# Doubling-level products of the per-head triangular inverse: order of the two matmul groups and their completion counts

A Trainium2 kernel in raw Bass, reviewed for correctness before it was run.

## The reference

~~~python
import math
import jax, jax.numpy as jnp
from jax import lax
import numpy as np
D_MODEL = 1024
BATCH = 1
SEQ = 256
DEPTH = 2
GRID_W = 64
CTX_LEN = 256
N_HEADS = 16
N_KV_HEADS = 4
HEAD_DIM = 64
GROUP = N_HEADS // N_KV_HEADS
ROPE_THETA = 10000.0
Q_BLOCK = 128
CONV_WIDTH = 3
SC_WIDTH = D_MODEL
DN_HEADS = 8
DN_DIM = 128
DN_CHUNK = 64
D_FF = 2816
N_BRANCH = 3
N_SUB = 3
EPS = 1e-6
ATT_Q = N_HEADS * HEAD_DIM
ATT_KV = N_KV_HEADS * HEAD_DIM
DN_W = DN_HEADS * DN_DIM
BRANCH_W = ATT_Q
SPLIT_SIZES = (ATT_Q, ATT_KV, ATT_KV, SC_WIDTH, SC_WIDTH, SC_WIDTH, 3 * DN_W, DN_W, DN_HEADS, DN_HEADS, DN_HEADS, DN_HEADS, N_BRANCH * D_MODEL)
D_IN_PROJ = ATT_Q + 2 * ATT_KV + 3 * SC_WIDTH + 4 * DN_W + 4 * DN_HEADS + N_BRANCH * D_MODEL
kernel_name = 'hybrid_dit_gqa_shortconv_gdn_macaron'
def _rmsnorm(x, g):
    xf = x.astype(jnp.float32)
    y = xf * lax.rsqrt(jnp.mean(xf * xf, axis=-1, keepdims=True) + EPS)
    return (y * g.astype(jnp.float32)).astype(x.dtype)
def _l2norm(x):
    return x * lax.rsqrt(jnp.sum(x * x, axis=-1, keepdims=True) + EPS)
def _adaln(cond, w, b):
    return (jax.nn.silu(cond) @ w + b).reshape(cond.shape[0], 3 * N_SUB, D_MODEL)
def _modulate(x, g, mod, j):
    return _rmsnorm(x, g) * (1 + mod[:, 3 * j + 1, None]) + mod[:, 3 * j, None]
def _ffn_half(h, mod, j, g, w1, w3, w2):
    u = _modulate(h, g, mod, j)
    return h + 0.5 * mod[:, 3 * j + 2, None] * ((jax.nn.silu(u @ w1) * (u @ w3)) @ w2)
def _split_cols(z):
    return jnp.split(z, [int(s) for s in np.cumsum(SPLIT_SIZES)[:-1]], axis=-1)
def _dwconv(x, w):
    p = w.shape[0] // 2
    return lax.conv_general_dilated(x, w[:, None, :].astype(x.dtype), window_strides=(1,), padding=[(p, p)],
                                    dimension_numbers=('NWC', 'WIO', 'NWC'), feature_group_count=x.shape[-1])
def _rope_2d(rows):
    row = jnp.repeat(jnp.arange(rows, dtype=jnp.float32), GRID_W)
    col = jnp.tile(jnp.arange(GRID_W, dtype=jnp.float32), rows)
    n_freq = HEAD_DIM // 4
    inv = ROPE_THETA ** (-jnp.arange(n_freq, dtype=jnp.float32) / n_freq)
    ang = jnp.concatenate([row[:, None] * inv, col[:, None] * inv], axis=-1)
    return jnp.cos(ang), jnp.sin(ang)
def _apply_rope(x, cos, sin):
    c = cos[None, :, None, :].astype(x.dtype)
    s = sin[None, :, None, :].astype(x.dtype)
    x1, x2 = jnp.split(x, 2, axis=-1)
    return jnp.concatenate([x1 * c - x2 * s, x1 * s + x2 * c], axis=-1)
def _att_qkv(p, q_norm_g, k_norm_g):
    B, T = p[0].shape[:2]
    q = _rmsnorm(p[0].reshape(B, T, N_HEADS, HEAD_DIM), q_norm_g)
    k = _rmsnorm(p[1].reshape(B, T, N_KV_HEADS, HEAD_DIM), k_norm_g)
    v = p[2].reshape(B, T, N_KV_HEADS, HEAD_DIM)
    return q, k, v
def _group(q):
    B, T = q.shape[:2]
    return q.reshape(B, T, N_KV_HEADS, GROUP, HEAD_DIM)
def _attend(q, k, v):
    s = jnp.einsum('bqhgd,bkhd->bhgqk', q * HEAD_DIM ** -0.5, k).astype(jnp.float32)
    p = jax.nn.softmax(s, axis=-1).astype(v.dtype)
    return jnp.einsum('bhgqk,bkhd->bqhgd', p, v)
def _attention_blocked(q, k, v):
    B, T = q.shape[:2]
    nb = T // Q_BLOCK
    qb = jnp.moveaxis(_group(q).reshape(B, nb, Q_BLOCK, N_KV_HEADS, GROUP, HEAD_DIM), 1, 0)
    ob = lax.map(lambda qi: _attend(qi, k, v), qb)
    return jnp.moveaxis(ob, 0, 1).reshape(B, T, ATT_Q)
def _short_conv(p, w):
    return p[3] * _dwconv(p[4] * p[5], w)
def _gated_delta_chunked(q, k, v, g, beta, s0):
    B, T, H, Dk = q.shape
    Dv = v.shape[-1]
    nc = T // DN_CHUNK
    def chunks(t):
        t = t.reshape((B, nc, DN_CHUNK, H) + t.shape[3:])
        return jnp.moveaxis(t, (1, 3), (0, 2))
    qc = chunks(q) * Dk ** -0.5
    kc, vc, bc = chunks(k), chunks(v), chunks(beta)
    gc = jnp.cumsum(chunks(g), axis=-1)
    idx = jnp.arange(DN_CHUNK)
    incl = idx[:, None] >= idx[None, :]
    strict = idx[:, None] > idx[None, :]
    diff = gc[..., :, None] - gc[..., None, :]
    decay_mat = jnp.where(incl, jnp.exp(jnp.where(incl, diff, 0.0)), 0.0)
    kb = kc * bc[..., None]
    a_mat = jnp.where(strict, jnp.einsum('nbhid,nbhjd->nbhij', kb, kc) * decay_mat, 0.0)
    rhs = jnp.concatenate([vc * bc[..., None], kb * jnp.exp(gc)[..., None]], axis=-1)
    sol = lax.linalg.triangular_solve(a_mat, rhs, left_side=True, lower=True, unit_diagonal=True)
    u, w = sol[..., :Dv], sol[..., Dv:]
    attn_intra = jnp.einsum('nbhid,nbhjd->nbhij', qc, kc) * decay_mat
    def step(s, inp):
        q_i, k_i, u_i, w_i, g_i, a_i = inp
        v_new = u_i - jnp.einsum('bhcd,bhde->bhce', w_i, s)
        o = jnp.einsum('bhcd,bhde->bhce', q_i * jnp.exp(g_i)[..., None], s) + jnp.einsum('bhij,bhje->bhie', a_i, v_new)
        g_last = g_i[..., -1:]
        s = s * jnp.exp(g_last)[..., None] + jnp.einsum('bhcd,bhce->bhde', k_i * jnp.exp(g_last - g_i)[..., None], v_new)
        return s, o
    s_fin, o = lax.scan(step, s0, (qc, kc, u, w, gc, attn_intra))
    return jnp.moveaxis(o, (0, 2), (1, 3)).reshape(B, T, H, Dv), s_fin
def _dn_inputs(p, dn_conv):
    y = jax.nn.silu(_dwconv(p[6], dn_conv)).astype(jnp.float32)
    B, T = y.shape[:2]
    q, k, v = [t.reshape(B, T, DN_HEADS, DN_DIM) for t in jnp.split(y, 3, axis=-1)]
    return (_l2norm(q), _l2norm(k), v) + tuple(t.astype(jnp.float32) for t in p[8:12])
def _dn_bidirectional(pl, pc, dn_a_log, dn_dt_bias):
    B = pl[0].shape[0]
    o_lat, o_ctx = None, None
    for d in range(2):
        def prep(p):
            g = -jnp.exp(dn_a_log[d].astype(jnp.float32)) * jax.nn.softplus(p[3 + d] + dn_dt_bias[d].astype(jnp.float32))
            beta = jax.nn.sigmoid(p[5 + d])
            ins = (p[0], p[1], p[2], g, beta)
            return tuple(jnp.flip(t, axis=1) for t in ins) if d == 1 else ins
        s0 = jnp.zeros((B, DN_HEADS, DN_DIM, DN_DIM), jnp.float32)
        oc, sc = _gated_delta_chunked(*prep(pc), s0)
        ol, _ = _gated_delta_chunked(*prep(pl), sc)
        if d == 1:
            oc, ol = jnp.flip(oc, axis=1), jnp.flip(ol, axis=1)
        o_lat = ol if o_lat is None else o_lat + ol
        o_ctx = oc if o_ctx is None else o_ctx + oc
    return o_lat, o_ctx
def _dn_output(o, gate, g):
    B, T = o.shape[:2]
    y = _rmsnorm(o, g) * jax.nn.silu(gate.astype(jnp.float32).reshape(B, T, DN_HEADS, DN_DIM))
    return y.reshape(B, T, DN_W).astype(gate.dtype)
def _merge(att, conv, dn, gz, w_br, w_out):
    gates = jax.nn.sigmoid(gz)
    m = (gates[..., :D_MODEL] * (att @ w_br[0])
         + gates[..., D_MODEL:2 * D_MODEL] * (conv @ w_br[1])
         + gates[..., 2 * D_MODEL:] * (dn @ w_br[2]))
    return m @ w_out
def _token_mixer(u, uc, cos, sin, w_in, b_in, q_norm_g, k_norm_g, sc_conv, dn_conv, dn_a_log, dn_dt_bias,
                 dn_norm_g, w_br, w_out, with_ctx_out):
    pl = _split_cols(u @ w_in + b_in)
    pc = _split_cols(uc @ w_in + b_in)
    ql, kl, vl = _att_qkv(pl, q_norm_g, k_norm_g)
    qc, kc, vc = _att_qkv(pc, q_norm_g, k_norm_g)
    ql, kl = _apply_rope(ql, cos, sin), _apply_rope(kl, cos, sin)
    k_all = jnp.concatenate([kc, kl], axis=1)
    v_all = jnp.concatenate([vc, vl], axis=1)
    att_l = _attention_blocked(ql, k_all, v_all)
    conv_l = _short_conv(pl, sc_conv)
    dn_l, dn_c = _dn_bidirectional(_dn_inputs(pl, dn_conv), _dn_inputs(pc, dn_conv), dn_a_log, dn_dt_bias)
    out_l = _merge(att_l, conv_l, _dn_output(dn_l, pl[7], dn_norm_g), pl[12], w_br, w_out)
    if not with_ctx_out:
        return out_l, None
    B, Lc = uc.shape[:2]
    att_c = _attend(_group(qc), kc, vc).reshape(B, Lc, ATT_Q)
    conv_c = _short_conv(pc, sc_conv)
    out_c = _merge(att_c, conv_c, _dn_output(dn_c, pc[7], dn_norm_g), pc[12], w_br, w_out)
    return out_l, out_c
def setup_inputs(seed: int = 0) -> dict:
    key = jax.random.key(seed)
    ks = jax.random.split(key, 24)
    f32 = jnp.float32
    D = D_MODEL
    def nrm(k, shape, scale):
        return jax.random.normal(k, shape, f32) * scale
    dt = jnp.exp(jax.random.uniform(ks[17], (DEPTH, 2, DN_HEADS), f32, math.log(1e-3), math.log(1e-1)))
    return {
        'x': nrm(ks[0], (BATCH, SEQ, D), 1.0),
        'c': nrm(ks[1], (BATCH, D), 1.0),
        'ctx': nrm(ks[2], (BATCH, CTX_LEN, D), 1.0),
        'c_ctx': nrm(ks[3], (D,), 1.0),
        'w_ada': nrm(ks[4], (DEPTH, D, 3 * N_SUB * D), 0.5 * D ** -0.5),
        'b_ada': nrm(ks[5], (DEPTH, 3 * N_SUB * D), 0.02),
        'norm_g': 1.0 + nrm(ks[6], (DEPTH, N_SUB, D), 0.05),
        'ffn_w1': nrm(ks[7], (DEPTH, 2, D, D_FF), D ** -0.5),
        'ffn_w3': nrm(ks[8], (DEPTH, 2, D, D_FF), D ** -0.5),
        'ffn_w2': nrm(ks[9], (DEPTH, 2, D_FF, D), D_FF ** -0.5),
        'w_in': nrm(ks[10], (DEPTH, D, D_IN_PROJ), D ** -0.5),
        'b_in': nrm(ks[11], (DEPTH, D_IN_PROJ), 0.02),
        'q_norm_g': 1.0 + nrm(ks[12], (DEPTH, HEAD_DIM), 0.05),
        'k_norm_g': 1.0 + nrm(ks[13], (DEPTH, HEAD_DIM), 0.05),
        'sc_conv': nrm(ks[14], (DEPTH, CONV_WIDTH, SC_WIDTH), CONV_WIDTH ** -0.5),
        'dn_conv': nrm(ks[15], (DEPTH, CONV_WIDTH, 3 * DN_W), CONV_WIDTH ** -0.5),
        'dn_a_log': jnp.log(jax.random.uniform(ks[16], (DEPTH, 2, DN_HEADS), f32, 1.0, 16.0)),
        'dn_dt_bias': dt + jnp.log(-jnp.expm1(-dt)),
        'dn_norm_g': 1.0 + nrm(ks[18], (DEPTH, DN_DIM), 0.05),
        'w_br': nrm(ks[19], (DEPTH, N_BRANCH, BRANCH_W, D), BRANCH_W ** -0.5),
        'w_out': nrm(ks[20], (DEPTH, D, D), D ** -0.5),
        'final_norm_g': 1.0 + nrm(ks[21], (D,), 0.05),
    }
def reference(x, c, ctx, c_ctx, w_ada, b_ada, norm_g, ffn_w1, ffn_w3, ffn_w2, w_in, b_in, q_norm_g, k_norm_g,
              sc_conv, dn_conv, dn_a_log, dn_dt_bias, dn_norm_g, w_br, w_out, final_norm_g):
    n = x.shape[1]
    rows = n // GRID_W
    cos, sin = _rope_2d(rows)
    h, hc = x, ctx
    c_ctx_b = c_ctx[None]
    for l in range(DEPTH):
        last = l == DEPTH - 1
        ml = _adaln(c, w_ada[l], b_ada[l])
        mc = _adaln(c_ctx_b, w_ada[l], b_ada[l])
        h = _ffn_half(h, ml, 0, norm_g[l, 0], ffn_w1[l, 0], ffn_w3[l, 0], ffn_w2[l, 0])
        hc = _ffn_half(hc, mc, 0, norm_g[l, 0], ffn_w1[l, 0], ffn_w3[l, 0], ffn_w2[l, 0])
        u = _modulate(h, norm_g[l, 1], ml, 1)
        uc = _modulate(hc, norm_g[l, 1], mc, 1)
        o, oc = _token_mixer(u, uc, cos, sin, w_in[l], b_in[l], q_norm_g[l], k_norm_g[l], sc_conv[l], dn_conv[l],
                             dn_a_log[l], dn_dt_bias[l], dn_norm_g[l], w_br[l], w_out[l], not last)
        h = h + ml[:, 5, None] * o
        h = _ffn_half(h, ml, 2, norm_g[l, 2], ffn_w1[l, 1], ffn_w3[l, 1], ffn_w2[l, 1])
        if not last:
            hc = hc + mc[:, 5, None] * oc
            hc = _ffn_half(hc, mc, 2, norm_g[l, 2], ffn_w1[l, 1], ffn_w3[l, 1], ffn_w2[l, 1])
    return _rmsnorm(h, final_norm_g)
_drawn_inputs = setup_inputs
def setup_inputs(seed=0):
    import zlib
    import numpy as np
    out = dict(_drawn_inputs(seed))
    spreads = {}
    factors = {'ctx': 2.742, 'b_in': 4.514, 'q_norm_g': 8.0, 'k_norm_g': 8.0, 'dn_norm_g': 7.252}
    for name, (base, spread) in spreads.items():
        noise = np.random.default_rng([zlib.crc32(name.encode()), seed]).standard_normal(out[name].shape)
        drawn = base * np.exp(spread * noise) if base else spread * noise
        out[name] = __import__('jax').numpy.asarray(drawn.astype(out[name].dtype))
    for name, factor in factors.items():
        out[name] = (out[name] * factor).astype(out[name].dtype)
    return out
~~~

## The kernel before

This version passed the check below.

Parts that the change does not touch are left out, as marked.

~~~python
from contextlib import ExitStack, contextmanager
import numpy as np
import concourse.bass as bass
from concourse import mybir
D = 1024
KT = D // 128
SEQ, CTX = 256, 256
T = CTX + SEQ
TC = T // 128
DEPTH = 2
HD = 64
NH, NKV = 16, 4
DNH = 8
DFF = 2816
FT = DFF // 128
EPS = 1e-6
NEG = -1.0e30
PIECES = (8, 8, 6)
assert sum(PIECES) == FT
OQ, OK, OV = 0, 1024, 1280
O3, O4, O5 = 1536, 2560, 3584
ODN, OG, OAB, OGZ = 4608, 7680, 8704, 8736
D_IN = 11808
V_KV = 0
V_Q = 4
V_QG, V_KG = 12, 13
V_HEAD = 14
HV = 13
V_CONV = V_HEAD + DNH * HV
CV = 6
V_GZ = V_CONV + KT * CV
V_NG = V_GZ + 24
V_DNG = V_NG + 24
NVL = V_DNG + 1
V_FG = 2 * NVL
V_C = V_FG + KT
V_ADA = V_C + 2 * KT
NV = V_ADA + 2 * 72
C_ID, C_OFF, C_ONE, C_SEL = 0, 128, 256, 384
C_FIRST = 388
C_BLK, C_PERM = 388, 516
C_LV = 644
C_NM = C_LV + 7 * 128
C_CUM = C_NM + 256
C_COS, C_SIN = C_CUM + 256, C_CUM + 512
C_S4 = C_CUM + 768
NC = C_S4 + 32
R_AB, R_DT, R_AL = 0, 32, 48
NR = 64
HB_G, HB_GC, HB_NEG, HB_BETA, HB_KD, HB_TOT = range(6)
HBN = 48
MODS = 72
LEADS = 4
# ... lines 54 to 98 left out
def build(nc, stream, h_in, vecs_in, rows_in, wab_in, consts_in, cond_in, gcd, out):
    f32, f32r, f16 = mybir.dt.float32, mybir.dt.float32r, mybir.dt.float16
    ALU, ACT, AX = mybir.AluOpType, mybir.ActivationFunctionType, mybir.AxisListType
    ds = bass.ds
    P = plan()
    NB = P["blocks"]
    ctx = ExitStack()
    with ctx:
        def sb(name, shape, dt=f32):
            return ctx.enter_context(nc.sbuf_tensor(name, shape, dt))
        def sem(name):
            return ctx.enter_context(nc.semaphore(name))
# ... lines 111 to 144 left out
        bank = [ctx.enter_context(nc.psum_tensor(f"bank{i}", [128, 512], f32)) for i in range(8)]
# ... lines 146 to 160 left out
        SM = m[:, 2048:3072]
# ... lines 162 to 183 left out
        DT = m[:, 0:1024].rearrange("p (d t) -> p d t", d=2)
        Qt = m[:, 1024:2048].rearrange("p (d t) -> p d t", d=2)
        eo = Qt
        AT = m[:, 2048:3072].rearrange("p (d t) -> p d t", d=2)
        IT = m[:, 3072:4096].rearrange("p (d t) -> p d t", d=2)
        eg = gcr
        X, XT, Sm = (scr_r[:, k, :].rearrange("p (d t) -> p d t", d=2) for k in range(3))
        level = adaw[:, :, :].rearrange("p s n -> p (s n)")[:, 512:2048].bitcast(f16)
        ATh, QTh, Pm = (level[:, 1024 * k:1024 * k + 1024].rearrange("p (d t) -> p d t", d=2) for k in range(3))
        vraw = AT
        kept = adaw[:, :, :].rearrange("p s (a t) -> p (s a) t", a=2)
# ... lines 195 to 202 left out
        PT = gcr
# ... lines 204 to 230 left out
        E = {n: sem(n) for n in (
            "hv_ready", "hb_ready", "hgc_ready", "tap_ready", "conv_ready", "silu_ready", "hsq_ready", "low_square",
            "l2_sum", "l2_rstd", "kn_ready", "qn_ready", "k_turned", "v_turned", "ktok_ready", "vtok_ready",
            "gram", "kq_sum", "kq_ready", "gs_ready", "dm_ready", "dt_ready", "eg_ready", "qt_ready", "it_ready",
            "at_ready", "atr_ready", "a_turned", "l_ready", "pm_ready", "q_sum", "qi_sum", "qtr_ready",
            "x_ready", "xt_ready", "lx_sum", "sm_ready", "x2_sum", "x2_ready", "xf_sum", "xf_ready",
            "ks_sum", "r_ready", "y_sum", "vn_ready", "vd_ready", "vn1_ready", "vd1_ready", "ds_sum", "s_ready", "o_sum", "osq_ready",
            "on_sum", "on_rstd", "eo_ready", "on_ready", "bh_ready", "head_ready")}
        dve_step, act_step = sem("dve_step"), sem("act_step")
        A = {n: sem(n) for n in (
            "a_x", "a_sq", "a_sum", "a_rstd", "a_norm", "a_swap", "a_done", "a_vx", "a_vturn", "a_vtok",
            "s_sum", "s_max", "s_exp", "s_scaled", "s_turned", "s_pt", "s_pv", "att_hi", "att_low", "gate_raw")}
        C = {n: sem(n) for n in ("c_vec", "c_p4", "c_out", "c_hi", "br_gate", "mh_ready", "mx_ready")}
# ... lines 244 to 282 left out
        FIRST = ([(t, j) for j0 in (0, 2) for t in range(4) for j in (j0, j0 + 1)],
                 [(t, j) for t in range(4, KT) for j in (0, 1)], [(t, 2) for t in range(4, KT)], [(t, 3) for t in range(4, KT)])
        HALF_FIRST = [*((t, j) for t in range(KT) for j in range(3)), *((t, 3) for t in range(KT))]
        OPENING = ((0, 0), (0, 1), (1, 0), (1, 1), (0, 2), (1, 2), (2, 0), (2, 1), (2, 2), (0, 3), (1, 3), (2, 3),
# ... lines 287 to 432 left out
        def _(act):
# ... lines 434 to 613 left out
            def prep_tap(l, b, n):
# ... lines 615 to 622 left out
                y, p = (v.rearrange("p (s t) -> p s t", s=2)[:, a:2, :] for v in (x, bank[n][:, :]))
                for lo, hi, e in ((1, CTX - 1, 9), (0, 1, 0), (CTX - 1, CTX, 6)):
                    last = act.activation(y[:, :, lo:hi], p[:, :, lo:hi], ACT.Identity, scale=hv[:, 5 + 3 * j:6 + 3 * j],
                                          bias=hx[:, e + j:e + j + 1])
                last.then_inc(E["tap_ready"], 1)
# ... lines 628 to 685 left out
                        act.wait_ge(E["hgc_ready"], f + 1)
                    for c in range(TC):
                        s = slice(128 * c, 128 * c + 128)
                        last = act.activation(DT[:, d, s], DT[:, d, s], ACT.Exp, bias=hgc[:, 4 * d + c:4 * d + c + 1])
                    last.then_inc(E["dt_ready"], 1)
            def state_decays(l, b):
                c0 = CTX if l == DEPTH - 1 else 0
                for d in range(2):
                    act.activation(eg[:, d, c0:T], eg[:, d, c0:T], ACT.Exp).then_inc(E["eg_ready"], 1)
            def output_and_front(l, b, output, front):
                c0 = CTX if l == DEPTH - 1 else 0
                o, f = l * DNH + b - 1, l * DNH + b
                def low_a(d):
                    act.wait_ge(E["at_ready"], 2 * f + d + 1)
                    act.activation(ATh[:, d, :], AT[:, d, :], ACT.Copy).then_inc(E["atr_ready"], 1)
                if output:
                    act.wait_ge(E["o_sum"], o + 1)
                    act.activation(eo[:, 0, c0:T], bank[6][:, c0:T], ACT.Square).then_inc(E["osq_ready"], 1)
                if front:
                    act.wait_ge(E["v_turned"], f + 1)
                    act.activation(vtok, bank[2][:, :], ACT.Copy).then_inc(E["vtok_ready"], 1)
                    act.wait_ge(E["k_turned"], f + 1)
                    act.activation(ktok, bank[5][:, :], ACT.Copy).then_inc(E["ktok_ready"], 1)
                if output:
                    act.wait_ge(E["on_sum"], o + 1)
                    rsqrt(eo[:, 1, c0:T], bank[7][:, c0:T], 128, E["on_rstd"])
                if front:
                    act.wait_ge(E["kq_sum"], f + 1)
                    act.activation(KQs[:, c0:T], bank[3][:, c0:T], ACT.Copy).then_inc(E["kq_ready"], 1)
                    low_a(0)
                    low_a(1)
                    if output:
                        split(P[("head", l)][0] + b + 2, 0)
                    silu_table()
                if output:
                    have(act, E["on_ready"], o + 1)
                    act.activation(bh[:, ds(b - 1, 1), c0:T].rearrange("p a t -> p (a t)"), gate[:, c0:T],
                                   ACT.Copy).then_inc(E["bh_ready"], 1)
            def head(l, b, follow):
                c0 = CTX if l == DEPTH - 1 else 0
                B0, G0 = P[("head", l)]
                B = B0 + b
                o = l * DNH + b - 1
                for v in range(7):
                    for d in range(2):
                        if v < 6:
                            act.wait_ge(E["q_sum"], 14 * o + 2 * v + d + 1)
                            act.activation(QTh[:, d, :], bank[4 + d][:, :], ACT.Copy).then_inc(E["qtr_ready"], 1)
                        else:
                            act.wait_ge(E["qi_sum"], 2 * o + d + 1)
                            act.activation(X[:, d, :], bank[7 - d][:, :], ACT.Copy, scale=-1.0).then_inc(E["x_ready"], 1)
                        at = 2 * v + d
                        if follow and at == 1:
                            prep_tap(l, b, 0)
                        if follow and at == 3:
                            load_rows(l, b)
                            prep_tap(l, b, 1)
                        if not follow and at in (1, 2):
                            key_in(l, at - 1)
                        if at == 6:
                            have(act, E["head_ready"], o)
                            act.activation(gate[:, c0:T], gpre[:, c0:T], ACT.Silu)
                        if not follow and at == 10:
                            value_in(l, 0)
                        if follow and at == 7:
                            prep_silu(l, b, 0)
                        if follow and at == 9:
                            prep_tap(l, b, 2)
                        if follow and at == 10:
                            prep_silu(l, b, 1)
                        if not follow and at == 11:
                            split(B + 1, 1)
                        if not follow and at == 12:
                            split(B + 1, 2)
                if follow:
                    prep_silu(l, b, 2)
                    log_exp()
                    prep_log(l, b)
                for d in range(2):
                    act.wait_ge(E["x2_sum"], 2 * o + d + 1)
                    act.activation(X[:, d, :], bank[7 - d][:, :], ACT.Copy, scale=-1.0).then_inc(E["x2_ready"], 1)
                if follow:
                    prep_rsqrt(l, b)
                    scan_step(o, 0)
                    decays(l, b)
                    scan_step(o, 1)
                    split(B + 1, 1)
                    gate_in(l, b)
                    split(B + 1, 2)
                    scan_step(o, 2)
                    split(B + 1, 3)
                    state_decays(l, b)
                    scan_step(o, 3)
# ... lines 779 to 836 left out
            def raw_gates(l):
                B, _ = P[("gates", l)]
# ... lines 839 to 845 left out
            def first_gates(l):
                B, G = P[("gates", l)]
# ... lines 848 to 860 left out
            def branch(l, r):
                B0, G0 = P[("br", l, r)]
                c0 = CTX if l == DEPTH - 1 else 0
                def step(i, last=False):
                    B = B0 + i
# ... lines 866 to 894 left out
            def attention(l):
                c0 = CTX if l == DEPTH - 1 else 0
                L = l * NVL
                na = 10 * l + 2
                log_exp()
                for j in range(8):
                    B = P[("q", l)][0] + j // 4
# ... lines 902 to 912 left out
                N = len(pairs)
# ... lines 914 to 976 left out
            def conv(l):
                B0, G0 = P[("conv", l)]
                c0 = CTX if l == DEPTH - 1 else 0
                with steps.loop(0, 2, 0) as i:
                    B = B0 + 3 * i
# ... lines 982 to 1041 left out
        def _(dve):
# ... lines 1043 to 1377 left out
            def output_and_front(l, b, output, front):
# ... lines 1379 to 1384 left out
                        last = stt(out=AT[:, d, s], in0=Gs[:, s], scalar=hb[:, hcol(HB_BETA, d, c)], in1=DT[:, d, s],
                                   op0=ALU.mult, op1=ALU.mult)
                    last.then_inc(E["at_ready"], 1)
                def first_level(d):
                    dve.wait_ge(E["a_turned"], 2 * f + d + 1)
                    dve.tensor_tensor(c4d(lmat[:, d, :]), c4d(bank[7 if d == 0 else 2][:, :]), bc(ident, TC, 128),
                                      ALU.add).then_inc(E["l_ready"], 1)
                    dve.wait_ge(E["l_ready"], 2 * f + d + 1)
                    dve.tensor_tensor(c4d(Pm[:, d, :]), c4d(lmat[:, d, :]), bc(cst[:, C_LV:C_LV + 128], TC, 128),
                                      ALU.mult).then_inc(E["pm_ready"], 1)
                if front:
                    if output:
                        dve.wait_ge(E["vn_ready"], TC * o + TC)
                        dve.wait_ge(E["vn1_ready"], TC * o + TC)
                    dve.tensor_copy(hb[:, :], tab[:, ds(b, 1), :].rearrange("p a n -> p (a n)")).then_inc(E["hb_ready"], 1)
                    k_norm(l, b)
                    q_norm(l, b)
                    if output:
                        dve.wait_ge(lo_ready, 4 * (P[("head", l)][0] + b + 1) + 3)
                        split(P[("head", l)][0] + b + 1, 3)
                if front:
                    dve.wait_ge(E["gram"], f + 1)
                    dve.tensor_tensor(c4d(Gs), c4d(bank[4][:, :]), bc(cst[:, C_OFF:C_OFF + 128], TC, 128), ALU.mult).then_inc(E["gs_ready"], 1)
                    dve.wait_ge(E["gs_ready"], f + 1)
                    dve.wait_ge(E["hb_ready"], f + 1)
                    low_a(0)
                    low_a(1)
                if output:
                    dve.wait_ge(E["on_rstd"], o + 1)
                    stt(out=eo[:, 0, c0:T], in0=bank[6][:, c0:T], scalar=vec[:, l * NVL + V_DNG:l * NVL + V_DNG + 1],
                        in1=eo[:, 1, c0:T], op0=ALU.mult, op1=ALU.mult).then_inc(E["eo_ready"], 1)
                if front:
                    first_level(0)
                    first_level(1)
                if output:
                    have(dve, E["eo_ready"], o + 1)
                    dve.tensor_tensor(gate[:, c0:T], gate[:, c0:T], eo[:, 0, c0:T], ALU.mult).then_inc(E["on_ready"], 1)
            def head(l, b, follow):
                B = P[("head", l)][0] + b
                o = l * DNH + b - 1
                if follow:
                    prep_vec(l, b)
                    prep_decay(l, b)
                for v in range(1, 7):
                    mask = bc(cst[:, C_LV + 128 * v:C_LV + 128 * v + 128], TC, 128)
                    for d in range(2):
                        dve.wait_ge(E["q_sum"], 14 * o + 2 * (v - 1) + d + 1)
                        dve.tensor_tensor(c4d(Pm[:, d, :]), c4d(bank[7 - d][:, :]), mask, ALU.mult).then_inc(E["pm_ready"], 1)
                        at = 2 * (v - 1) + d
                        if follow and at in (2, 6, 10):
                            prep_conv(l, b, at // 4, second=False)
                        if follow and at in (4, 8, 11):
                            prep_conv(l, b, (at - 1) // 4 if at == 11 else at // 4 - 1, first=False)
                for d in range(2):
                    dve.wait_ge(E["q_sum"], 14 * o + 12 + d + 1)
                    dve.tensor_tensor(c4d(XT[:, d, :]), bc(ident, TC, 128), c4d(bank[4 + d][:, :]), ALU.subtract).then_inc(E["xt_ready"], 1)
                    if not follow and d == 0:
                        dve.wait_ge(lo_ready, 4 * (B + 1) + 1)
                        split(B + 1, 1)
                for d in range(2):
                    dve.wait_ge(E["lx_sum"], 2 * o + d + 1)
                    dve.tensor_tensor(c4d(Sm[:, d, :]), c4d(bank[4 + d][:, :]), bc(ident, TC, 128), ALU.subtract).then_inc(E["sm_ready"], 1)
                if not follow:
                    split(B + 1, 2)
                for d in range(2):
                    dve.wait_ge(E["xf_sum"], 2 * o + d + 1)
                    dve.tensor_tensor(XTf[:, d, :], XT[:, d, :].bitcast(f32), bank[7 - d][:, :], ALU.subtract).then_inc(E["xf_ready"], 1)
                dve.wait_ge(E["it_ready"], 2 * o + 2)
                for s in range(TC):
                    for d in range(2):
                        c = chunk(d, s)
                        if s:
                            dve.wait_ge(E["ks_sum"], 6 * o + 2 * (s - 1) + d + 1)
                            stt(out=Rr[:, d, :], in0=bank[4 + d][:, 0:128], scalar=hb[:, hcol(HB_NEG, d, c)],
                                in1=vtok[:, 128 * c:128 * c + 128], op0=ALU.mult, op1=ALU.add).then_inc(E["r_ready"], 1)
                    c = chunk(0, s)
                    dve.wait_ge(E["y_sum"], 8 * o + 2 * s + 1)
                    if s < TC - 1:
                        dve.tensor_scalar(vd[:, 0, :], bank[4][:, 128:256], hb[:, hcol(HB_KD, 0, c)], None,
                                          ALU.mult).then_inc(E["vd_ready"], 1)
                    dve.tensor_scalar(vn[:, 0, :], bank[4][:, 128:256], hb[:, hcol(HB_BETA, 0, c)], None,
                                      ALU.mult).then_inc(E["vn_ready"], 1)
                    if s < TC - 1:
                        for d in range(2):
                            c = chunk(d, s)
                            dve.wait_ge(E["ds_sum"], 6 * o + 2 * s + d + 1)
                            if s == 0:
                                dve.tensor_copy(St[:, 0, d, :], state_bank(d, follow)).then_inc(E["s_ready"], 1)
                            else:
                                dve.wait_ge(E["s_ready"], 6 * o + 2 * (s - 1) + d + 1)
                                stt(out=St[:, s % 2, d, :], in0=St[:, (s - 1) % 2, d, :], scalar=hb[:, hcol(HB_TOT, d, c)],
                                    in1=state_bank(d, follow), op0=ALU.mult, op1=ALU.add).then_inc(E["s_ready"], 1)
                if not follow:
                    split(B + 1, 3)
                    if l == DEPTH - 1:
                        split(B + 2, 0)
                        split(B + 2, 1)
                output_and_front(l, b, True, follow)
            HSTEPS = 3
            def heads(l):
                B0 = P[("head", l)][0]
# ... lines 1486 to 1516 left out
            def branch(l, r):
# ... lines 1518 to 1520 left out
                def step(i, last=False):
                    B = B0 + i
# ... lines 1523 to 1571 left out
            def attention(l):
                c0 = CTX if l == DEPTH - 1 else 0
                L = l * NVL
# ... lines 1575 to 1579 left out
                N = len(pairs)
# ... lines 1581 to 1638 left out
            def conv(l):
# ... lines 1640 to 1646 left out
                with steps.loop(0, 2, 4 * 4 - 2) as i:
                    B = B0 + 3 * i
# ... lines 1649 to 1730 left out
        def _(pe):
            mm = pe.matmul
            def paired(B, j, x, kts, ready, lo, hi):
                if lo == 0:
                    pe.wait_ge(lo_ready, 4 * B + j + 1)
                for t in range(lo // 3, hi // 3):
                    w = slice(128 * t, 128 * t + 128)
                    if ready is not None:
# ... lines 1739 to 1742 left out
                    if t < kts - 1:
                        mm(bank[j][:, CTX:T], wlo[:, j, w], x[:, t, CTX:T], start=False, stop=False)
                if hi == 3 * kts:
                    last.then_inc(panel_done, 1)
            def panel(B, j, xh, xl, c0, kts=KT, ready=None, lo=0, hi=None, to=None, c1=T, done=panel_done, pair=None):
                hi = 3 * kts if hi is None else hi
                if pair is not None:
                    paired(B, j, pair, kts, ready, lo, hi)
                    return
                if lo == 0:
                    pe.wait_ge(lo_ready, 4 * B + j + 1)
                w = lambda t, a: a[:, j, 128 * t:128 * t + 128]
                for n in range(lo, hi):
                    t, r = n // 3, n % 3
                    if ready is not None and r == 0:
                        pe.wait_ge(ready[0], ready[1] + t + 1)
                    a, x = ((whi, xh), (whi, xl), (wlo, xh))[r]
                    last = mm(bank[j if to is None else to][:, c0:c1], w(t, a), x[:, t, c0:c1], start=n == 0, stop=n == 3 * kts - 1)
                if hi == 3 * kts and done is not None:
                    last.then_inc(done, 1)
            def keep_busy(n, b=4):
# ... lines 1764 to 1803 left out
            def first_down(B, G, c0, kts, tile):
                pair_free(G, 0)
                for t in range(kts):
                    for j in range(2):
                        panel(B, j, bh, bl, c0, kts=kts, ready=(hid_ready, tile) if j == 0 else None, lo=3 * t, hi=3 * t + 3,
                              pair=bh if c0 else None)
            def last_products(B0, G0, n, xh, xl, c0, kts=KT, ready=None, tile=None):
                for i in range(2):
                    for j in range(4):
# ... lines 1813 to 1817 left out
                        if halved(n) and (i, j) == (1, 3):
                            panel(B0 + 1, 3, xh, xl, 0, kts=kts, c1=CTX, done=half_done)
                            panel(B0 + 1, 3, xh, xl, CTX, kts=kts, hi=9, to=5)
                            sums_half(n, 0)
                            panel(B0 + 1, 3, xh, xl, CTX, kts=kts, lo=9, to=5)
                            keep_busy(3 if n == 2 else 4)
                            return
# ... lines 1825 to 1830 left out
            def first_panels(B, G, c0s, n, order):
                for t, j in order:
                    if t == 0:
                        pair_free(G, j)
                    panel(B, j, uh, ul, c0s[j], ready=(u_ready, 8 * n + 8 * extra(n)) if j == 0 else None, lo=3 * t, hi=3 * t + 3,
                          pair=uh if c0s[j] else None)
            def half_panels(B, G, n, k, order):
                a, b = half(k)
                for t, j in order:
                    if t == 0:
                        pair_free(G, j)
                    panel(B, j, uh, ul, a, c1=b, ready=(u_ready, 8 * n + 8 * extra(n) + 8 * k), lo=3 * t, hi=3 * t + 3,
                          done=panel_done if k else None)
            def ffn(l, f, n):
                c0 = CTX if l == DEPTH - 1 and f == 1 else 0
                tile0 = (2 * l + f) * FT
                for p, tiles in enumerate(PIECES):
                    B0, G0 = P[("up", l, f, p)]
                    def step(i, first):
                        B, G = B0 + i, G0 + i
# ... lines 1851 to 1905 left out
            def projections(l, b, issued, follow):
                B0, G0 = P[("head", l)]
                c0 = CTX if l == DEPTH - 1 else 0
                B, G = B0 + b, G0 + b
                at_ = [issued]
                def project(n):
                    n = n if follow else min(n, 192 - at_[0])
                    while n:
# ... lines 1914 to 1918 left out
                        all_tokens = nxt == 0 if not follow else j in (0, 2) or (nxt == 1 and isinstance(b, int) and b == DNH - 1)
                        panel(B + nxt, j, uh, ul, 0 if all_tokens else c0, lo=at, hi=at + k)
                        at_[0] += k
                        n -= k
                return project
            def output_and_front(l, b, output, front, project):
                B0, G0 = P[("head", l)]
                c0 = CTX if l == DEPTH - 1 else 0
                cs = [c for c in range(TC) if 128 * c >= c0]
                sl = lambda c: slice(128 * c, 128 * c + 128)
                o, f = l * DNH + b - 1, l * DNH + b
                fill = (4, 9, 7) if output else (8, 10, 6)
                if front:
# ... lines 1932 to 1934 left out
                    for c in range(TC):
                        last = mm(bank[4][:, sl(c)], qkv[:, 1, sl(c)], qkv[:, 1, sl(c)], start=True, stop=True)
                    last.then_inc(E["gram"], 1)
                if output:
# ... lines 1939 to 1941 left out
                    return
                pe.wait_ge(E["silu_ready"], 3 * f + 3)
                for c in range(TC):
                    last = pe.transpose(bank[2][:, sl(c)], qkv[:, 2, sl(c)], ident)
                last.then_inc(E["v_turned"], 1)
                for c in range(TC):
                    last = pe.transpose(bank[5][:, sl(c)], qkv[:, 1, sl(c)], ident)
                last.then_inc(E["k_turned"], 1)
                project(fill[0])
                pe.wait_ge(E["qn_ready"], f + 1)
                have(pe, pair_done[1], G0 + b + 1)
                for c in cs:
                    last = mm(bank[3][:, sl(c)], qkv[:, 1, sl(c)], qkv[:, 0, sl(c)], start=True, stop=True)
                last.then_inc(E["kq_sum"], 1)
                project(fill[1])
                if not output:
                    keep_busy(4 if l else 3, 7)
                for d in range(2):
                    pe.wait_ge(E["at_ready"], 2 * f + d + 1)
                    if d == 0 and output:
                        pe.wait_ge(E["on_rstd"], o + 1)
                    if d == 1:
                        pe.wait_ge(E["vtok_ready"], f + 1)
                    for c in range(TC):
                        last = pe.transpose(bank[7 if d == 0 else 2][:, sl(c)], AT[:, d, sl(c)], ident)
                    last.then_inc(E["a_turned"], 1)
                    project(fill[2])
            def head(l, b, follow):
                c0 = CTX if l == DEPTH - 1 else 0
                project = projections(l, b, 48, follow)
                o = l * DNH + b - 1
                cs = [c for c in range(TC) if 128 * c >= c0]
                sl = lambda c: slice(128 * c, 128 * c + 128)
                def level(v, d):
                    pe.wait_ge(E["pm_ready"], 14 * o + 2 * v + d + 1)
                    q, qt = bank[7 - d], bank[4 + d]
                    if v == 0:
                        pe.wait_ge(E["atr_ready"], 2 * o + d + 1)
                        x = ATh
                    else:
                        pe.wait_ge(E["qtr_ready"], 12 * o + 2 * (v - 1) + d + 1)
                        x = QTh
                    blk = 1 << v
                    lo, hi = (0, 128) if v == 0 else (blk, 128) if d == 0 else (0, 128 - blk)
                    changed = lambda ap: ap.rearrange("p (n w s) -> p n w s", w=2, s=blk)[:, :, d, :] if v else ap
                    for c in range(TC):
                        mm(qt[:, 128 * c + lo:128 * c + hi], Pm[:, d, sl(c)], x[:, d, 128 * c + lo:128 * c + hi],
                           start=v == 0 and c == 0, stop=False, skip_group_check=True)
                    for c in range(TC):
                        last = mm(changed(q[:, sl(c)]), x[:, d, sl(c)], changed(Pm[:, d, sl(c)]), start=v == 0 and c == 0, stop=False,
                                  skip_group_check=True)
                    last.then_inc(E["q_sum"], 1)
                    if v == 6:
                        mm(q[:, :], nidr[:, :], bc(idr[:, :], TC, 128), start=False, stop=False,
                           skip_group_check=True).then_inc(E["qi_sum"], 1)
                for v in range(7):
                    fill = 3
                    if v == 0:
                        pe.wait_ge(E["gs_ready"], o + 1)
                    level(v, 0)
                    if v == 0:
                        pe.wait_ge(E["l_ready"], 2 * o + 2)
                        pe.wait_ge(E["kq_ready"], o + 1)
                    project(fill)
                    if v == 0:
                        pe.wait_ge(E["ktok_ready"], o + 1)
                        have(pe, E["eo_ready"], o)
                    level(v, 1)
                    project(fill)
                    if follow and v == 6:
                        square_sum(l, b, 0)
                for d in range(2):
                    pe.wait_ge(E["xt_ready"], 2 * o + d + 1)
                    for c in range(TC):
                        last = mm(bank[4 + d][:, sl(c)], lmat[:, d, sl(c)], XT[:, d, sl(c)].bitcast(f32), start=True, stop=True)
                    last.then_inc(E["lx_sum"], 1)
                project(3)
                if follow:
                    square_sum(l, b, 1)
                for d in range(2):
                    pe.wait_ge(E["x_ready"], 2 * o + d + 1)
                    pe.wait_ge(E["sm_ready"], 2 * o + d + 1)
                    for c in range(TC):
                        last = mm(bank[7 - d][:, sl(c)], Sm[:, d, sl(c)], X[:, d, sl(c)], start=False, stop=c == TC - 1, skip_group_check=True)
                    last.then_inc(E["x2_sum"], 1)
                project(3)
                for d in range(2):
                    pe.wait_ge(E["x2_ready"], 2 * o + d + 1)
                    for c in range(TC):
                        last = mm(bank[7 - d][:, sl(c)], X[:, d, sl(c)], Sm[:, d, sl(c)], start=True, stop=True)
                    last.then_inc(E["xf_sum"], 1)
                project(3)
                more = (lambda n: n) if follow else (lambda n: {1: 3, 2: 4, 3: 8}[n] * (2 if c0 else 1))
                first = [True]
                for s in range(TC):
                    if s:
                        for d in range(2):
                            c = chunk(d, s)
                            pe.wait_ge(E["s_ready"], 6 * o + 2 * (s - 1) + d + 1)
                            mm(bank[4 + d][:, 0:128], qkv[:, 1, sl(c)], St[:, (s - 1) % 2, d, :], start=True, stop=True).then_inc(E["ks_sum"], 1)
                        project(more(1))
                    for d in range(2):
                        c = chunk(d, s)
                        if s == 0:
                            pe.wait_ge(E["xf_ready"], 2 * o + d + 1)
                            r = vtok[:, sl(c)]
                        else:
                            pe.wait_ge(E["r_ready"], 6 * o + 2 * (s - 1) + d + 1)
                            r = Rr[:, d, :]
                        mm(bank[4 + d][:, 128:256], XTf[:, d, sl(c)], r, start=True, stop=True).then_inc(E["y_sum"], 1)
                    project(more(2))
                    for d in range(2):
                        c = chunk(d, s)
                        if s < TC - 1:
                            if d == 0:
                                pe.wait_ge(E["vd_ready"], (TC - 1) * o + s + 1)
                            else:
                                pe.wait_ge(E["vd1_ready"], (TC - 1) * o + s + 1)
                                if not follow:
                                    pe.wait_ge(E["vn1_ready"], TC * o + s + 1)
                            mm(state_bank(d, follow), ktok[:, sl(c)], vd[:, d, :], start=True, stop=True).then_inc(E["ds_sum"], 1)
                    for d in range(2):
                        c = chunk(d, s)
# ... lines 2065 to 2070 left out
                        if s:
                            mm(bank[6][:, sl(c)], St[:, (s - 1) % 2, d, :], Qt[:, d, sl(c)], start=first[0], stop=False, skip_group_check=True)
                            first[0] = False
                        last = mm(bank[6][:, sl(c)], vn[:, d, :], IT[:, d, sl(c)], start=first[0],
                                  stop=False, skip_group_check=True)
                        first[0] = False
                    project(more(1) if s < TC - 1 else 1)
# ... lines 2078 to 2092 left out
            def heads(l, n):
# ... lines 2094 to 2107 left out
                pair_free(G0, 2)
                panel(B0, 2, uh, ul, c0s[2], hi=6)
                ab_turn(l)
                panel(B0, 2, uh, ul, c0s[2], lo=6)
                ab_sums(l)
                panel(B0, 3, uh, ul, c0s[3], hi=12)
                pe.wait_ge(gct_ready, l + 1)
                pe.transpose(bank[7][0:64, 256:384], SM[:, 896:960], ident).then_inc(gct_turned, 1)
                panel(B0, 3, uh, ul, c0s[3], lo=12)
                project = projections(l, 0, 96, True)
                project(12)
# ... lines 2119 to 2126 left out
            def branch(l, r, ready):
                B0, G0 = P[("br", l, r)]
                c0 = CTX if l == DEPTH - 1 else 0
                if r == 0:
                    if c0:
                        have(pe, E["head_ready"], DNH * l + DNH - 1)
                        pair_free(G0, 0)
                        for j in range(2):
                            panel(B0, j, bh, bl, c0, hi=21)
                    for s, n in ready:
                        have(pe, s, n)
                if r == 0 and c0:
                    have(pe, E["eo_ready"], DNH * (l + 1))
                    panel(B0, 0, bh, bl, c0, lo=21)
                    v_turn(l)
                    panel(B0, 1, bh, bl, c0, lo=21)
                    pair_free(G0, 2)
                    panel(B0, 2, bh, bl, c0, hi=12)
                    qk_sum(10 * l, 0)
                    panel(B0, 2, bh, bl, c0, lo=12)
                    qk_swap(10 * l, kT[:, 0, :])
                    panel(B0, 3, bh, bl, c0)
# ... lines 2149 to 2189 left out
            def attention(l):
# ... lines 2191 to 2195 left out
                N = len(pairs)
# ... lines 2197 to 2199 left out
                def fill(n):
                    while n:
                        t, at = issued[0] // 24, issued[0] % 24
                        k = min(n, 24 - at)
                        if at == 0 and t >= 3:
                            pe.wait_ge(A["gate_raw"], 6 * l + t)
                        panel(B1 + t // 4, t % 4, uh, ul, c0, lo=at, hi=at + k, to=gate_bank(t))
                        issued[0] += k
                        n -= k
# ... lines 2209 to 2249 left out
                for j in range(10):
# ... lines 2251 to 2255 left out
                    if j < 8:
                        if j < 4:
                            pair_free(G0, at)
                        else:
                            pe.wait_ge(A["a_x"], na + j - 3)
                        panel(B, at, uh, ul, c0, hi=6)
                    if j >= 2:
                        qk_swap(na + j - 2, q_tile(j - 2))
                    if j < 8:
                        panel(B, at, uh, ul, c0, lo=6, hi=12)
                    if 1 <= j <= 8:
                        qk_sum(na + j - 1, c0)
                    if j < 8:
                        panel(B, at, uh, ul, c0, lo=12)
                    if j == 8:
                        fill(12 * wide)
# ... lines 2272 to 2330 left out
def _tables():
# ... lines 2332 to 2347 left out
    GW = 64
# ... lines 2349 to 2352 left out
    c[:, C_COS:C_COS + 256] = np.tile(cos, (4, 1))
    c[:, C_SIN:C_SIN + 256] = np.tile(np.concatenate([-sin, sin]), (2, 1))
# ... lines 2355 to 2369 left out
def _stream(w_ada, ffn_w1, ffn_w3, ffn_w2, w_in, w_br, w_out):
    P = plan()
# ... lines 2372 to 2459 left out
def kernel(**inputs):
# ... lines 2461 to 2474 left out
    aps = [nc.dram_tensor(k, v.shape, mybir.dt.float32, kind="ExternalInput").ap() for k, v in arrays.items()]
    out = nc.dram_tensor("out", (D, SEQ), mybir.dt.float32, kind="ExternalOutput").ap()
    gcd = nc.dram_tensor("gc_rows", (DEPTH * DNH, 1024), mybir.dt.float32, kind="Internal").ap()
# ... lines 2478 to 2481 left out
~~~

## The change

Each doubling level of the triangular inverse forms two products per direction: one in `bank[7 - d]`, which the vector engine masks into the next `Pm`, and one in `bank[4 + d]`, which the scalar engine copies into `QTh`. The change issues the `q` product first and signals `q_sum` after each product instead of once after both. The vector engine can then start masking while the tensor engine is still forming the second product. The waits on the vector and scalar engines are renumbered to two increments per level and direction, 28 per head.

~~~diff
--- before.py
+++ after.py
@@ -728,9 +728,9 @@
                 o = l * DNH + b - 1
                 for v in range(7):
                     for d in range(2):
                         if v < 6:
-                            act.wait_ge(E["q_sum"], 14 * o + 2 * v + d + 1)
+                            act.wait_ge(E["q_sum"], 28 * o + 4 * v + 2 * d + 2)
                             act.activation(QTh[:, d, :], bank[4 + d][:, :], ACT.Copy).then_inc(E["qtr_ready"], 1)
                         else:
                             act.wait_ge(E["qi_sum"], 2 * o + d + 1)
                             act.activation(X[:, d, :], bank[7 - d][:, :], ACT.Copy, scale=-1.0).then_inc(E["x_ready"], 1)
@@ -1427,17 +1427,17 @@
                     prep_decay(l, b)
                 for v in range(1, 7):
                     mask = bc(cst[:, C_LV + 128 * v:C_LV + 128 * v + 128], TC, 128)
                     for d in range(2):
-                        dve.wait_ge(E["q_sum"], 14 * o + 2 * (v - 1) + d + 1)
+                        dve.wait_ge(E["q_sum"], 28 * o + 4 * (v - 1) + 2 * d + 1)
                         dve.tensor_tensor(c4d(Pm[:, d, :]), c4d(bank[7 - d][:, :]), mask, ALU.mult).then_inc(E["pm_ready"], 1)
                         at = 2 * (v - 1) + d
                         if follow and at in (2, 6, 10):
                             prep_conv(l, b, at // 4, second=False)
                         if follow and at in (4, 8, 11):
                             prep_conv(l, b, (at - 1) // 4 if at == 11 else at // 4 - 1, first=False)
                 for d in range(2):
-                    dve.wait_ge(E["q_sum"], 14 * o + 12 + d + 1)
+                    dve.wait_ge(E["q_sum"], 28 * o + 24 + 2 * d + 2)
                     dve.tensor_tensor(c4d(XT[:, d, :]), bc(ident, TC, 128), c4d(bank[4 + d][:, :]), ALU.subtract).then_inc(E["xt_ready"], 1)
                     if not follow and d == 0:
                         dve.wait_ge(lo_ready, 4 * (B + 1) + 1)
                         split(B + 1, 1)
@@ -1984,13 +1984,14 @@
                     blk = 1 << v
                     lo, hi = (0, 128) if v == 0 else (blk, 128) if d == 0 else (0, 128 - blk)
                     changed = lambda ap: ap.rearrange("p (n w s) -> p n w s", w=2, s=blk)[:, :, d, :] if v else ap
                     for c in range(TC):
-                        mm(qt[:, 128 * c + lo:128 * c + hi], Pm[:, d, sl(c)], x[:, d, 128 * c + lo:128 * c + hi],
-                           start=v == 0 and c == 0, stop=False, skip_group_check=True)
-                    for c in range(TC):
                         last = mm(changed(q[:, sl(c)]), x[:, d, sl(c)], changed(Pm[:, d, sl(c)]), start=v == 0 and c == 0, stop=False,
                                   skip_group_check=True)
+                    last.then_inc(E["q_sum"], 1)
+                    for c in range(TC):
+                        last = mm(qt[:, 128 * c + lo:128 * c + hi], Pm[:, d, sl(c)], x[:, d, 128 * c + lo:128 * c + hi],
+                                  start=v == 0 and c == 0, stop=False, skip_group_check=True)
                     last.then_inc(E["q_sum"], 1)
                     if v == 6:
                         mm(q[:, :], nidr[:, :], bc(idr[:, :], TC, 128), start=False, stop=False,
                            skip_group_check=True).then_inc(E["qi_sum"], 1)
~~~

## The check

The check is the build for the chip, then a run in the instruction-level simulator with its race detector on. The run must end, and the outputs must be finite and agree with the reference within bounds. The ways it can end:

A. it passes
B. a data race: two accesses to the same memory (SBUF, PSUM or DRAM) that nothing orders, a PSUM bank conflict among them
C. a semaphore race: a wait that different increments can meet, or an increment or clear that is not ordered with a wait and can change what the wait sees
D. deadlock or hang: instructions wait on each other for ever, whether the build finds the cycle, the simulator stops, or the run times out
E. NaN or inf turns up in an output or on the way
F. wrong values: finite, but they differ from the reference by more than the check allows
G. a read of memory that was never written or still holds another tile's data, or an access out of bounds
H. the build refuses the kernel: no space, an operand or instruction that the hardware rules do not allow, or a check of the builder such as low-precision accumulation
I. the chip stops the program with an error

## The review, before the run

**Counts.** There are 7 levels, 2 directions and 2 increments, so 28 per head.
- For level v and direction d, the first increment brings `q_sum` to `28*o + 4*v + 2*d + 1` and the second to `+ 2`.
- The scalar engine waits for `28 * o + 4 * v + 2 * d + 2`, the second increment, before it reads `bank[4 + d]`. This is right.
- The vector engine's mask step for level v waits for `28 * o + 4 * (v - 1) + 2 * d + 1`, the first increment of level v-1. At that point the `q` group is complete.
- The final `XT` step reads `bank[4 + d]` and waits for `28 * o + 24 + 2 * d + 2`, the second increment of level 6. This is right.
- All increments come from the tensor engine in program order, so no wait can be met by a different increment. No visible `q_sum` wait keeps the old stride of 14.

**PSUM.** While the vector engine reads `bank[7 - d]`, the tensor engine writes `bank[4 + d]`. With d=0 that is bank 7 against bank 4, and with d=1 bank 6 against bank 5, so they do not collide. The next write of `bank[7 - d]` waits for `pm_ready`, which follows that read. The next write of `bank[4 + d]` waits for `qtr_ready`. The start flags are still one per bank, at v=0, c=0. Swapping the groups changes no accumulation, because the two use separate banks.

**QTh.** Both groups read `x[:, d, ...]`. The scalar engine overwrites `QTh[:, d, :]` only after the second increment, so both groups have finished reading it. Safe.

**Pm.** This is the place that deserves the least trust. `Pm` has one 512-column slot per direction in `level`, with no alternation by level. Both groups read it:
- the `q` group takes `changed(Pm[:, d, sl(c)])` as its moving operand;
- the `qt` group takes `Pm[:, d, sl(c)]` as its stationary operand.

The vector engine writes the same slot with `dve.tensor_tensor(c4d(Pm[:, d, :]), c4d(bank[7 - d][:, :]), mask, ALU.mult)`.

Before the change, the single increment came after both groups, so it also announced that every read of `Pm[:, d, :]` was over. Now the increment the vector engine waits for comes after the `q` group only, and the four `qt` matmuls that read `Pm` follow it.

Take o=0, v=1, d=0. The vector engine waits for `q_sum` >= 1. The tensor engine reaches 1 at the end of the `q` group of `level(0, 0)`, then issues four matmuls with `Pm[:, 0, sl(c)]` as weights. The vector engine is free to rewrite all 512 columns of `Pm[:, 0, :]` during those four.

Nothing else orders the pair. The `pm_ready` wait in `level(1, 0)` orders the new write before later reads, not the earlier reads before the write. The vector engine's previous waits (`a_turned`, `l_ready`) precede the level. The fillers `prep_vec` and `prep_decay` may delay it in time, but they do not order it against these reads. In-order issue on the tensor engine does not hold back another engine.

This is an unordered read and write of SBUF. It recurs for the rewrites at v=1..6 in both directions, twelve per head. Waiting for the second increment, or alternating two `Pm` slots, would close it. On values, an early overwrite would give `qt` the next level's factors, but the race detector should report the conflict before any output is compared.

**Other.**
- The next head's `first_level` writes `Pm` after the vector engine's wait on the last level's second increment. Safe.
- `qi_sum` still follows both groups at v=6, so the `X` copy is safe.
- No wait exceeds the total number of increments, and each asks only for products that the tensor engine issues before it waits for the waiter, so no new deadlock appears.
- Shapes, dtypes and operands are unchanged.

Chances: A 4%, B 91%, C 1%, D 1%, E 0.5%, F 1.5%, G 0.5%, H 0.4%, I 0.1%.

Forecast: B

## The result

The version failed with a data race.

~~~text
RaceCondition: Single-core race (core 0)
WRITE(ada_raw) without proper synchronization with prior op READ(ada_raw) which is PE instruction #1967, but this WRITE is only synchronized with PE instructions through #1966.
Prior Instruction I-14860 :  PE Matmult out=[dt.float32@bank4_set:[[512, 128], [1, 128]]] in=[dt.float16@ada_raw_set+1024:[[4096, 128], [1, 128]], dt.float16@ada_raw_set+3072:[[4096, 128], [1, 128]]] start_tensor_calc=True stop_tensor_calc=False tile_size=(128, 128) tile_position=(0, 0) 
Current Instruction I-7579 : DVE TensorTensor wait:S[q_sum]>=R[DVE_tmp_7576] out=[dt.float16@ada_raw_set+3072:[[4096, 128], [1, 512]]] in=[dt.float32@bank7_set:[[512, 128], [1, 512]], dt.float32@cst_set+772:[[2596, 128], [0, 4], [1, 128]]] op=AluOpType.mult  update:S[pm_ready]++1
~~~

## The repair

A later version passed the same check. Against the failing version:

~~~diff
--- before.py
+++ after.py
@@ -723,19 +723,19 @@
                                    ACT.Copy).then_inc(E["bh_ready"], 1)
             def head(l, b, follow):
                 c0 = CTX if l == DEPTH - 1 else 0
                 B0, G0 = P[("head", l)]
                 B = B0 + b
                 o = l * DNH + b - 1
                 for v in range(7):
                     for d in range(2):
                         if v < 6:
-                            act.wait_ge(E["q_sum"], 28 * o + 4 * v + 2 * d + 2)
+                            act.wait_ge(E["q_sum"], 14 * o + 2 * v + d + 1)
                             act.activation(QTh[:, d, :], bank[4 + d][:, :], ACT.Copy).then_inc(E["qtr_ready"], 1)
                         else:
                             act.wait_ge(E["qi_sum"], 2 * o + d + 1)
                             act.activation(X[:, d, :], bank[7 - d][:, :], ACT.Copy, scale=-1.0).then_inc(E["x_ready"], 1)
                         at = 2 * v + d
                         if follow and at == 1:
                             prep_tap(l, b, 0)
                         if follow and at == 3:
                             load_rows(l, b)
@@ -1422,27 +1422,27 @@
             def head(l, b, follow):
                 B = P[("head", l)][0] + b
                 o = l * DNH + b - 1
                 if follow:
                     prep_vec(l, b)
                     prep_decay(l, b)
                 for v in range(1, 7):
                     mask = bc(cst[:, C_LV + 128 * v:C_LV + 128 * v + 128], TC, 128)
                     for d in range(2):
-                        dve.wait_ge(E["q_sum"], 28 * o + 4 * (v - 1) + 2 * d + 1)
+                        dve.wait_ge(E["q_sum"], 14 * o + 2 * (v - 1) + d + 1)
                         dve.tensor_tensor(c4d(Pm[:, d, :]), c4d(bank[7 - d][:, :]), mask, ALU.mult).then_inc(E["pm_ready"], 1)
                         at = 2 * (v - 1) + d
                         if follow and at in (2, 6, 10):
                             prep_conv(l, b, at // 4, second=False)
                         if follow and at in (4, 8, 11):
                             prep_conv(l, b, (at - 1) // 4 if at == 11 else at // 4 - 1, first=False)
                 for d in range(2):
-                    dve.wait_ge(E["q_sum"], 28 * o + 24 + 2 * d + 2)
+                    dve.wait_ge(E["q_sum"], 14 * o + 12 + d + 1)
                     dve.tensor_tensor(c4d(XT[:, d, :]), bc(ident, TC, 128), c4d(bank[4 + d][:, :]), ALU.subtract).then_inc(E["xt_ready"], 1)
                     if not follow and d == 0:
                         dve.wait_ge(lo_ready, 4 * (B + 1) + 1)
                         split(B + 1, 1)
                 for d in range(2):
                     dve.wait_ge(E["lx_sum"], 2 * o + d + 1)
                     dve.tensor_tensor(c4d(Sm[:, d, :]), c4d(bank[4 + d][:, :]), bc(ident, TC, 128), ALU.subtract).then_inc(E["sm_ready"], 1)
                 if not follow:
                     split(B + 1, 2)
@@ -1979,21 +1979,20 @@
                         pe.wait_ge(E["atr_ready"], 2 * o + d + 1)
                         x = ATh
                     else:
                         pe.wait_ge(E["qtr_ready"], 12 * o + 2 * (v - 1) + d + 1)
                         x = QTh
                     blk = 1 << v
                     lo, hi = (0, 128) if v == 0 else (blk, 128) if d == 0 else (0, 128 - blk)
                     changed = lambda ap: ap.rearrange("p (n w s) -> p n w s", w=2, s=blk)[:, :, d, :] if v else ap
                     for c in range(TC):
-                        last = mm(changed(q[:, sl(c)]), x[:, d, sl(c)], changed(Pm[:, d, sl(c)]), start=v == 0 and c == 0, stop=False,
-                                  skip_group_check=True)
-                    last.then_inc(E["q_sum"], 1)
+                        mm(changed(q[:, sl(c)]), x[:, d, sl(c)], changed(Pm[:, d, sl(c)]), start=v == 0 and c == 0, stop=False,
+                           skip_group_check=True)
                     for c in range(TC):
                         last = mm(qt[:, 128 * c + lo:128 * c + hi], Pm[:, d, sl(c)], x[:, d, 128 * c + lo:128 * c + hi],
                                   start=v == 0 and c == 0, stop=False, skip_group_check=True)
                     last.then_inc(E["q_sum"], 1)
                     if v == 6:
                         mm(q[:, :], nidr[:, :], bc(idr[:, :], TC, 128), start=False, stop=False,
                            skip_group_check=True).then_inc(E["qi_sum"], 1)
                 for v in range(7):
                     fill = 3
~~~

## Which parts matter

Each of these was run through the same check:

- only the part of the repair at lines 1988 to 1990 (from `last = mm(changed(q[:, sl(c)]), x[:, d, sl(c)], changed(Pm[:, d, sl(c)`) of the failing version: deadlocked ("DeadlockException: Deadlock detected! / simulate(): machine quiescent with 29 timeline(s) still parked — deadlock: /   core 0 I-14923: parked on DeviceAcquire { device: Engine { engine: PE, component: WAIT_STAGE }, role: OTHER, parts: DeviceParts { mask: 65535, mode: 0 } }")
- the repair without its part at lines 732 to 732 (from `act.wait_ge(E["q_sum"], 28 * o + 4 * v + 2 * d + 2)`) of the failing version: deadlocked ("DeadlockException: Deadlock detected! / simulate(): machine quiescent with 29 timeline(s) still parked — deadlock: /   core 0 I-14923: parked on DeviceAcquire { device: Engine { engine: PE, component: WAIT_STAGE }, role: OTHER, parts: DeviceParts { mask: 65535, mode: 0 } }")
- the repair without its part at lines 1431 to 1431 (from `dve.wait_ge(E["q_sum"], 28 * o + 4 * (v - 1) + 2 * d + 1)`) of the failing version: deadlocked ("DeadlockException: Deadlock detected! / simulate(): machine quiescent with 8 timeline(s) still parked — deadlock: /   core 0 I-14942: parked on SemWait { wait: SyncWait { sync_type: semaphore, id: 196, ant_name: Some("pm_ready"), wait_mode: sem_ge_reg, wait_value: None, wait_reg: Some("PE_tmp_14938") }, receive_overhead_ns: 12 }")
- the repair without its part at lines 1439 to 1439 (from `dve.wait_ge(E["q_sum"], 28 * o + 24 + 2 * d + 2)`) of the failing version: deadlocked ("DeadlockException: Deadlock detected! / simulate(): machine quiescent with 42 timeline(s) still parked — deadlock: /   core 0 I-15126: parked on DeviceAcquire { device: Engine { engine: PE, component: WAIT_STAGE }, role: OTHER, parts: DeviceParts { mask: 65535, mode: 0 } }")
- only the part of the repair at lines 732 to 732 (from `act.wait_ge(E["q_sum"], 28 * o + 4 * v + 2 * d + 2)`) of the failing version: failed with a data race, as before
- only the part of the repair at lines 1431 to 1431 (from `dve.wait_ge(E["q_sum"], 28 * o + 4 * (v - 1) + 2 * d + 1)`) of the failing version: failed with a data race, as before

## Why

**The fault.** `Pm` has one 512-column slot per direction and does not alternate by level. Each call of `level` on the tensor engine reads it twice, once in the `q` group into `bank[7 - d]` and once in the `qt` group into `bank[4 + d]`. The vector engine overwrites it for the next level:

`dve.tensor_tensor(c4d(Pm[:, d, :]), c4d(bank[7 - d][:, :]), mask, ALU.mult)`

In the version before, the only `q_sum` increment stood after both groups. It announced that `bank[7 - d]` was complete and also that all reads of `Pm[:, d, :]` were over. The failing version puts an increment between the groups, and the wait `28 * o + 4 * (v - 1) + 2 * d + 1` is met by that one. It covers the `q` group and says nothing about the `qt` reads that follow.

**The message, decoded.** `level` starts at float32 column 512 of `adaw`, which is float16 column 1024. So `ATh` is at 1024, `QTh` at 2048 and `Pm` at 3072.
- The read takes `ada_raw_set+1024` and `+3072`, writes 128 columns of bank 4 and has `start_tensor_calc=True`. That is the `qt` matmul with v=0, d=0, c=0.
- The write covers 512 columns from `+3072`, reads bank 7, and takes its mask at `cst_set+772`, which is 644 + 128·1. That is the vector step v=1, d=0.
- The write is ordered only through PE instruction #1966, and the read is #1967. This fits #1966 being the last `q` matmul, which carries the first increment, and #1967 the next matmul.

**The repair.** It removes the early increment, so the one increment again follows the last `qt` matmul. All reads of `Pm[:, d, :]` are then over before the vector engine's wait is met. This cures the race rather than hiding it, at the price of the early start. The `q`-first order stays and passes, so the swap of the groups was harmless.

The three wait lines must return to 14 per head with it, as the partial runs show. The counts below take o=0.
- Removing only the increment deadlocks, and so does leaving the scalar wait at its new number. On the tensor engine, `level(1, 0)` brings `q_sum` to 3 and `level(1, 1)` then waits for `qtr_ready` 2. The scalar engine's copy for v=0, d=1 would raise it, but that copy waits for `q_sum` 4, which only `level(1, 1)` can supply.
- Leaving the vector mask wait deadlocks. `level(2, 0)` waits for `pm_ready` 5, and the vector step v=2, d=0 that would raise it waits for `q_sum` 5, while `level(1, 1)` left it at 4. The printed park on `pm_ready` agrees.
- Leaving the `XT` wait deadlocks. It asks for 26 where a head gives 14, and the tensor engine waits for `xt_ready` before it goes on.
- Restoring only the scalar wait leaves the race. Restoring only the mask wait does too: at v=1, d=0 both formulas ask for 1.

A smaller repair, not run, would keep both increments and have the mask step wait for `28 * o + 4 * (v - 1) + 2 * d + 2`.

**Not settled.** The tool printed one conflict; the same race at the other levels and at d=1 follows from the code and was not reported. The loop trip of the failing write is not shown, and neither is whether any value would have come out wrong.

## On a chip

It can do harm: the vector engine may replace columns of `Pm` before the remaining `qt` matmuls read them, and those products would then mix two levels without an error. The Trainium skill (Trainium Architecture — The Big Picture) says engines run in parallel, ordered only by semaphores, and calls unsynchronised access to the same memory a real hazard. Whether the vector engine would win this race in practice is not shown; no run on a chip was made.

## The review in hindsight

The review forecast B and named the pair that the tool reported: the vector write of `Pm[:, 0, :]` at v=1, d=0 against the `qt` matmuls of `level(0, 0)`. The deciding step was to ask what the old single increment had protected besides the product it was named for: "it also announced that every read of `Pm[:, d, :]` was over." Checking both operands of both groups, and not only the two output banks, led there.

Its finding that the swap itself "changes no accumulation" is borne out, since the repair keeps the new order and passes. Its finding that the renumbered waits match 28 increments per head fits too: the failing version stopped on the race, and the deadlocks came only where counts were mixed. One of the two cures it offered, waiting for the second increment, is close to what the repair does; the review's own form of it was not run. No real flaw is visible.

## What to carry to other kernels

When an increment is moved earlier or split in two, list everything the old one ordered: the results it announced as ready and the input buffers it announced as free. A consumer that reads the early result and then overwrites an operand still needs a wait that covers the later reads, such as one for the later increment, or a second slot for that operand whose own reuse is ordered after the earlier reads. When the number of increments per trip changes, change every wait on that semaphore with it; here each mixture that was run of a single increment per group pair with a wait numbered for two deadlocked.
